# A change to a kernel

A Trainium2 kernel in raw Bass. Each change is traced through the code before it is run; then its result is given, and at the end why.

## The inputs

From the reference program:

~~~python
D_MODEL = 1024
BATCH = 1
SEQ = 256
DEPTH = 2
HEAD_DIM = 64
MIX_WIDTH = D_MODEL
DIFF_WIDTH = MIX_WIDTH // 2
DIFF_HEADS = DIFF_WIDTH // (2 * HEAD_DIM)
SWA_WIDTH = MIX_WIDTH - DIFF_WIDTH
SWA_Q_HEADS = SWA_WIDTH // HEAD_DIM
SWA_KV_HEADS = 2
SWA_GROUP = SWA_Q_HEADS // SWA_KV_HEADS
WINDOW = 128
BLOCK = 128
D_FF = ((8 * D_MODEL // 3 + 127) // 128) * 128
ROPE_THETA = 10000.0
ALPHA = (2.0 * DEPTH) ** 0.25
BETA = (8.0 * DEPTH) ** -0.25
LN_EPS = 1e-5
RMS_EPS = 1e-5
DQ = DIFF_HEADS * 2 * HEAD_DIM
DK = DIFF_HEADS * 2 * HEAD_DIM
DV = DIFF_HEADS * 2 * HEAD_DIM
SQ = SWA_Q_HEADS * HEAD_DIM
SK = SWA_KV_HEADS * HEAD_DIM
SV = SWA_KV_HEADS * HEAD_DIM
IN_COLS = DQ + DK + DV + SQ + SK + SV
CHUNK = 64
D_A = D_MODEL // 2
S5_H = 16
S5_G = D_A // S5_H
S5_P = 64
DT_MIN = 1e-3
DT_MAX = 1e-1
D_B = D_MODEL - D_A
POOL_WINDOWS = (2, 4, 8, 16)
POOL_GROUPS = len(POOL_WINDOWS)
POOL_C = D_B // POOL_GROUPS
SB_HEADS = 16
SB_HEAD_DIM = D_MODEL // SB_HEADS
TOP_K = 2
def setup_inputs(seed=0):
    out = dict(first_inputs(seed))
    for name, value in second_inputs(seed + 1).items():
        if name != "x":
            out[name + "_2"] = value
    return out
def setup_inputs(seed=0):
    import zlib
    import numpy as np
    out = dict(_drawn_inputs(seed))
    spreads = {}
    factors = {'swa_sink': 8.0,
     's5_lambda_re_2': 8.0,
     's5_b_im_2': 2.894,
     's5_c_re_2': 2.69,
     's5_c_im_2': 3.368,
     'ln_ffn_g_2': 3.963}
    for name, (base, spread) in spreads.items():
        noise = np.random.default_rng([zlib.crc32(name.encode()), seed]).standard_normal(out[name].shape)
        drawn = base * np.exp(spread * noise) if base else spread * noise
        out[name] = jnp.asarray(drawn.astype(out[name].dtype))
    for name, factor in factors.items():
        out[name] = (out[name] * factor).astype(out[name].dtype)
    return out
~~~

## The kernel

This version passes the check below. Parts that the changes do not touch are left out, as marked.

~~~python
import math
from contextlib import ExitStack, contextmanager
import numpy as np
import concourse.bass as bass
from concourse import mybir
ALU = mybir.AluOpType
ACT = mybir.ActivationFunctionType
F32 = mybir.dt.float32
F32R = mybir.dt.float32r
I32 = mybir.dt.int32
AX_X = mybir.AxisListType.X
P = 128
T = 256
TT = T // P
D = 1024
KD = D // P
DEPTH = 2
D_FF = ((8 * D // 3 + 127) // 128) * 128
HALF = 256
# ... lines 20 to 25 left out
HD = 64
# ... lines 27 to 29 left out
SWA_Q = 8
WINDOW = 128
N_EXPERTS = 16
# ... lines 33 to 45 left out
PAIR_ROUNDS = (N_EXPERTS // 2 - 2) // 2
# ... lines 47 to 54 left out
SLOTS = 64
# ... lines 56 to 65 left out
WORK_AT = 171968
C_FREQ, C_TIME, C_PAR, C_END = 0, 32, 288, 290
class Tally:
    def __init__(self, engine):
        self.engine, self.n, self.term = engine, {}, {}
    def __call__(self, sem, k=1):
# ... lines 72 to 76 left out
    def loop(self, rounds, per_round):
        start = {id(s): self.n.get(id(s), 0) for s, _ in per_round}
        before = dict(self.n)
        with self.engine.Fori(0, rounds) as i:
            self.term = {id(s): i * k for s, k in per_round}
            yield i
        for s, k in per_round:
            assert self.n.get(id(s), 0) - start[id(s)] == k, (s, k, self.n.get(id(s), 0) - start[id(s)])
            self.n[id(s)] = start[id(s)] + rounds * k
        for key, n in self.n.items():
            assert key in start or n == before.get(key), "a semaphore waited for, but not named"
        self.term = {}
def program(nc, a, out):
    with ExitStack() as ctx:
# ... lines 91 to 94 left out
        def sem(name):
            return ctx.enter_context(nc.semaphore(name))
# ... lines 97 to 106 left out
        ident = sb("ident", [P, P])
# ... lines 108 to 115 left out
        gates = sb("gates", [P, TT, N_EXPERTS])
        small = sb("small", [P, 384])
# ... lines 118 to 121 left out
        before = sb("before", [P, N_EXPERTS, N_EXPERTS])
        half_pi = sb("half_pi", [P, 1])
        position = sb("position", [P, TT], I32)
        work = nc.alloc_sbuf_tensor_at("work", [P, 14336], F32, offset=WORK_AT)
        slot_mem = nc.alloc_sbuf_tensor_at("slot_mem", [P, 12256], F32R, offset=WORK_AT)
# ... lines 127 to 130 left out
        y_pair, h_pair = ([ctx.enter_context(nc.psum_tensor(name, [P, TT, 512], F32)) for name in names]
                          for names in (("y0", "y1"), ("hh",)))
        y_bank = [[y_pair[c][:, t, :] for c in range(2)] for t in range(TT)]
        h_bank = [h_pair[0][:, t, :] for t in range(TT)]
        score = [h_pair[0], y_pair[1]]
        turn_pair = ctx.enter_context(nc.psum_tensor("turn", [P, TT, 512], F32))
        turn_bank = [turn_pair[:, t, :] for t in range(TT)]
# ... lines 138 to 146 left out
        y_half = sem("y_half")
# ... lines 148 to 159 left out
        dve_link = sem("dve_link")
# ... lines 161 to 211 left out
        ple_sig = sem("ple_sig")
        placed = sem("placed")
        overflow_known = sem("overflow_known")
        moe_loaded = [sem(f"moe_loaded{j}") for j in range(MOE_RING)]
        moe_used = [sem(f"moe_used{l}") for l in range(DEPTH)]
        x_mixed = sem("x_mixed")
        moe_out = sem("moe_out")
        slots_ready = [sem(f"slots_ready{l}") for l in range(DEPTH)]
        gathered = [sem(f"gathered{l}") for l in range(DEPTH)]
        xe_ready = [sem(f"xe_ready{l}") for l in range(DEPTH)]
# ... lines 222 to 227 stand in the diff
        down_done = [sem(f"down_done{l}") for l in range(DEPTH)]
        ye_ready = [sem(f"ye_ready{l}") for l in range(DEPTH)]
        block = ctx.enter_context(nc.Block())
        def moe_slot(l, j):
            return (raw, late)[j % 2][(BEFORE_MOE[l] + j // 2) % RAW]
        def wait_used(engine, l, e, i):
            if i % 2 == 0:
                engine.wait_ge(moe_used[l], e * 3 + i // 2 + 1)
            else:
                engine.wait_ge((gate_done, up_done, down_done)[i // 2][l], e + 1)
        @block.sync
        def _(sp):
            def units(at):
                return a["units"][bass.ds(at, 1)].rearrange("o p c -> (o p) c")
# ... lines 242 to 265 left out
            for q in range(BEFORE_MOE[0], BEFORE_MOE[1]):
                if q < BEFORE_MOE[0] + RAW:
                    j = 2 * (q - BEFORE_MOE[0])
                    wait_used(sp, 0, N_EXPERTS - 2 + j // EXPERT_UNITS, j % EXPERT_UNITS)
# ... lines 270 to 277 left out
        def carve(tensor, at, *dims):
            n = int(np.prod(dims))
            v = tensor[:, at:at + n]
            if len(dims) == 1:
                return v
            names = "abcd"[:len(dims)]
            return v.rearrange(f"p ({' '.join(names)}) -> p {' '.join(names)}",
                               **{k: d for k, d in zip(names[1:], dims[1:])})
# ... lines 286 to 303 left out
        after = carve(work, 8192 + 8 * ROW, 2, ROW)
# ... lines 305 to 327 left out
        router_w = carve(params, 784, KD, N_EXPERTS)
        router_b = carve(params, 912, N_EXPERTS)
# ... lines 330 to 333 left out
        minus_lam = carve(small, 0, DEPTH)
        lam_e = carve(small, 2, DEPTH, 2)
        nmax = carve(small, 24, 2, 2)
        neg_diff, diff_sum = (carve(params, at, TT, 2, DIFF_HEADS) for at in (984, 1000))
        neg_swa, swa_sum, sink_e = (carve(params, at, TT, SWA_Q) for at in (1016, 1032, 1048))
        ratio = carve(small, 8, 2, 1)
        ssq = carve(small, 28, TT, DIFF_HEADS)
        srs = carve(small, 36, TT, DIFF_HEADS)
        neg_sink = carve(small, 44, DEPTH, SWA_Q)
        s5v = [carve(small, 64 + 16 * i, 16) for i in range(20)]
        (dt5, ang5, mag5, k5, r5, sin5, cos5, phi5, abs5, lbr, lbi, den, fre, fim, tmpa, tmpb) = s5v[:16]
        ple_gate = carve(work, 0, TT, D)
        r_s = carve(work, 12288, TT, N_EXPERTS)
        r_sel = carve(work, 12320, TT, N_EXPERTS)
        r_two = carve(work, 12352, 8, TT * N_GROUPS)
        r_grp = carve(work, 12416, TT, N_GROUPS)
        r_rank = carve(work, 12424, TT, N_EXPERTS)
        r_sum = carve(work, 12456, TT)
        r_gt = carve(work, 12544, N_EXPERTS, N_EXPERTS)
        r_eq = carve(work, 12800, N_EXPERTS, N_EXPERTS)
        tri = carve(slot_mem, 11776, 2, P)
        chosen = carve(slot_mem, 12160, TT, N_EXPERTS)
        tri_ones = swa_mask[:, 0, :]
        slot_of = carve(small, 64, TT, N_EXPERTS)
        most = carve(small, 98, 1)
# ... lines 359 to 369 stand in the diff
        @block.gpsimd
        def _(pool):
            seen = Tally(pool)
            def link(ins):
                ins.then_inc(pool_link, 1)
                pool.wait_ge(pool_link, seen(pool_link))
            def load(dst, src, to=const_loaded):
                pool.dma_start(dst, src, allow_slow_non_contiguous=True).then_inc(to, 16)
            def load_ln(g, b):
                load(ln_gb[:, 0, :], g.partition_broadcast(P), gb_loaded)
                load(ln_gb[:, 1, :], b.partition_broadcast(P), gb_loaded)
# ... lines 381 to 383 left out
            pool.memset(ident[:, :], 0.0).then_inc(pool_link, 1)
            pool.wait_ge(pool_link, seen(pool_link))
            pool.affine_select(out=ident[:, :], in_=ident[:, :], compare_op=ALU.not_equal, fill=1.0, base=0,
# ... lines 387 to 405 left out
            pool.affine_select(out=before[:, :, :], in_=before[:, :, :], compare_op=ALU.is_gt, fill=0.0, base=0,
                               pattern=[[1, N_EXPERTS], [-1, N_EXPERTS]], channel_multiplier=0).then_inc(const_made, 1)
            def split_low(first, last):
# ... lines 409 to 422 left out
            for l in range(DEPTH):
# ... lines 424 to 429 left out
                pool.tensor_tensor(srs, srs, minus_half[:, 0:1].broadcast_to([P, TT, DIFF_HEADS]), ALU.pow)\
# ... lines 431 to 453 left out
            for i in range(S5_TILES):
# ... lines 455 to 457 left out
                    pool.wait_ge(y_part, seen(y_part))
                for j in range(2):
                    pool.tensor_tensor(n5[b][:, j], s5[:, b], trig[i // 4 % 2][:, j, q:q + 1, :].broadcast_to([P, 2, T]),
                                       ALU.mult).then_inc(st_ready, 1)
            ln_rstd(LN_EPS)
            next_ln(a["ln_ffn_g_2"][0], a["ln_ffn_b_2"][0])
            ln_rstd(LN_EPS)
            next_ln(a["ln_mix_g_2"][1], a["ln_mix_b_2"][1])
            load_p(1)
            split_low(BEFORE_MOE[0] + 4, BEFORE_MOE[0] + STICK_UNITS)
            ln_rstd(LN_EPS)
# ... lines 469 to 474 stand in the diff
            return pe.matmul(dst, left[1], right[0], start=False, stop=stop)
        @block.tensor
        def _(pe):
            seen = Tally(pe)
            n = [0]
            def unit(k):
                s = n[0] % RAW
                n[0] += 1
                pe.wait_ge(lo_ready, seen(lo_ready))
                return [w[s][:, :].rearrange("p (k c) -> p k c", k=k) for w in (hi, lo)]
            def xt_part(k, t):
                return xt_hi[:, k, t * P:(t + 1) * P], xt_lo[:, k, t * P:(t + 1) * P]
            def four(dst, w, u, t, meanwhile=None, first=None, last=None):
                first, last = u == 0 if first is None else first, u == 1 if last is None else last
                for k in range(4):
                    if meanwhile is not None and k == 3:
                        meanwhile()
                    mm = mm3(pe, dst, xt_part(4 * u + k, t), (w[0][:, k], w[1][:, k]), first and k == 0, last and k == 3)
                return mm
            def turn_block(t, b, bank_, src):
                for k in range(4):
                    mm = pe.transpose(turn_bank[bank_][:, k * P:(k + 1) * P],
                                      src[:, t, (4 * b + k) * P:(4 * b + k + 1) * P], ident[:, :])
                mm.then_inc(x_turned, 1)
            def turn_x(t, ready=x_ready):
                for b in range(2):
                    if ready is not None:
                        pe.wait_ge(ready, seen(ready))
                    turn_block(t, b, b, x)
            def turn_pair(r, get):
                if r >= 2:
                    pe.wait_ge(col_ready, seen(col_ready))
                for m in range(2):
                    for t in range(TT):
                        mm = pe.transpose(turn_bank[r % 2][:, m * T + t * P:m * T + (t + 1) * P], get(2 * r + m, t),
                                          ident[:, :])
# ... lines 511 to 538 left out
            def output(halves, cols):
                w = []
                def part(t, at):
# ... lines 542 to 547 left out
                    elif h_ == 1:
                        mm.then_inc(y_half, 1)
# ... lines 550 to 576 left out
            def down(first, last):
                w = unit(2)
                pe.wait_ge(ht_lo_ready, seen(ht_lo_ready))
                for t in range(TT):
                    for c in range(2):
                        mm = half_down(w, t, c, first, last)
                        if t == 0 and last:
                            mm.then_inc(y_half, 1)
                mm.then_inc(unit_used, 1)
            def gated(ready):
# ... lines 587 to 611 left out
                for c in range(2):
                    half_down(final, 0, c, False, True).then_inc(y_half, 1)
                for u in range(2):
                    four(h_bank[1][:, :], gate_up[u], u, 1).then_inc(unit_used, 1)
# ... lines 616 to 619 left out
                half_down(final, 1, 0, False, True).then_inc(y_half, 1)
                half_down(final, 1, 1, False, True).then_inc(unit_used, 1)
            def hybrid(l):
                def scores(i):
# ... lines 624 to 631 left out
                    for c in range(2):
                        rows = slice(HD * c, HD * c + HD)
# ... lines 634 to 676 left out
                def rows(first, last):
# ... lines 678 to 702 left out
                part = output((0, 1), (1, 0))
# ... lines 704 to 721 left out
            def stick_breaking():
                banks = [y_bank[t][c] for t in range(TT) for c in range(2)]
                def scores(p):
# ... lines 725 to 728 left out
                    for at, t, k in ((0, 0, 0), (P + 1, 1, 0), (2 * P + 1, 1, 1)):
# ... lines 730 to 732 left out
                        for c in range(2):
                            rows = slice(HD * c, HD * c + HD)
# ... lines 735 to 763 left out
                part = output((0, 1), (0, 1))
# ... lines 765 to 785 left out
            def s5_and_pool():
# ... lines 787 to 851 left out
                part = output((0, 1), (0, 1))
# ... lines 853 to 855 left out
            def gather(l, p, half, dst):
# ... lines 857 to 861 left out
                mm.then_inc(gathered[l], 1)
            def before_experts(l):
# ... lines 864 to 878 left out
                for u in range(2):
                    four(y_bank[1][0][:, :], w[u], u, 1).then_inc(unit_used, 1)
                last = unit(4)
# ... lines 882 to 891 left out
                last = unit(4)
                for t in range(TT):
                    mm = four(y_bank[t][1][:, :], last, 1, t)
                mm.then_inc(unit_used, 1)
                turn_h(p=True)
                pe.wait_ge(slots_ready[l], seen(slots_ready[l]))
                gather(l, 0, 0, turn_bank[1])
                gather(l, 0, 1, h_bank[1])
                pe.wait_ge(ple_sig, seen(ple_sig, 2 * TT))
                down(True, True)
            def experts(l):
                pe.wait_ge(overflow_known, l + 1)
                pe.wait_ge(xe_ready[l], seen(xe_ready[l], 2))
# ... lines 905 to 916 left out
            def gathered_experts(l):
                gate_bank, up_bank, xe_bank, ye_bank = h_bank[0], h_bank[1], turn_bank[0], turn_bank[1]
                def project(e, p, i, dst, done):
                    b = e % 2
                    for u in range(2):
                        w = moe_unit(l, e, i + u, 4)
                        for k in range(4):
                            for c in range(2):
                                rows = slice(SLOTS * c, SLOTS * c + SLOTS)
                                mm = pe.matmul(dst[rows, 0:HALF], xe[:, p, 4 * u + k, b * SLOTS:(b + 1) * SLOTS],
                                               w[:, k, c * HALF:(c + 1) * HALF], start=u == 0 and k == 0,
                                               stop=u == 1 and k == 3)
                        if u == 0:
                            mm.then_inc(moe_used[l], 1)
                    mm.then_inc(done, 1)
                def turn_expert(e):
# ... lines 933 to 939 stand in the diff
                def down_expert(e):
                    b = e % 2
                    pe.wait_ge(turned_ready[l], seen(turned_ready[l]))
                    for u in range(2):
                        w = moe_unit(l, e, 4 + u, 2)
                        for k in range(2):
                            left = turned[:, b, k * P + u * SLOTS:k * P + (u + 1) * SLOTS]
                            for c in range(2):
                                mm = pe.matmul(ye_bank[SLOTS * c:SLOTS * c + SLOTS, :], left, w[:, k, c * 512:(c + 1) * 512],
                                               start=u == 0 and k == 0, stop=u == 1 and k == 1)
# ... lines 950 to 972 stand in the diff
                            pe.wait_ge(slots_ready[l], seen(slots_ready[l]))
                        else:
                            pe.wait_ge(xe_ready[l], seen.ahead(xe_ready[l], 1))
                        gather(l, 1 - p, b, xe_bank)
                    turn_expert(e)
                    if first and b == 1:
                        pe.wait_ge(tile_taken, seen(tile_taken, TT))
                    if not (first and b == 0):
# ... lines 981 to 994 stand in the diff
                def expert(e, first=False, last=False):
                    for g in range(2):
                        for u in range(2):
                            w = moe_unit(l, e, 2 * g + u, 4)
                            for t in range(TT):
                                for k in range(4):
                                    for part in (xt_hi, xt_lo):
                                        mm = pe.matmul(banks[g][t][:, :], part[:, 4 * u + k, t * P:(t + 1) * P].bitcast(F32),
                                                       w[:, k, :], start=u == 0 and k == 0 and part is xt_hi,
                                                       stop=u == 1 and k == 3 and part is xt_lo)
                            if u == 0:
                                mm.then_inc(moe_used[l], 1)
                        mm.then_inc((gate_done, up_done)[g][l], 1)
                    pe.wait_ge(he_ready[l], seen(he_ready[l]))
                    for t in range(TT):
                        for k in range(4):
                            mm = pe.transpose(h_bank[k // 2][:, k % 2 * T + t * P:k % 2 * T + (t + 1) * P],
                                              he_all[:, t, k * P:(k + 1) * P], ident[:, :])
                    mm.then_inc(he_turned[l], 1)
                    pe.wait_ge(turned_ready[l], seen(turned_ready[l]))
                    if first:
                        pe.wait_ge(tile_taken, seen(tile_taken, TT))
                    w = [moe_unit(l, e, 4 + u, 2) for u in range(2)]
                    for t in range(TT):
                        for c in range(2):
                            for k in range(4):
                                mm = pe.matmul(y_bank[t][c][:, :], turned_all[:, k, t * P:(t + 1) * P],
                                               w[k // 2][:, k % 2, c * 512:(c + 1) * 512], start=first and k == 0,
                                               stop=last and k == 3)
                                if t == 1 and c == 1 and k == 1:
                                    mm.then_inc(moe_used[l], 1)
                            if t == 0 and last:
                                mm.then_inc(y_half, 1)
                    mm.then_inc(down_done[l], 1)
                for e in range(2):
                    expert(e, first=e == 0)
                with seen.loop(N_EXPERTS // 2 - 2, [(s, 16) for s in moe_loaded] + [(he_ready[l], 2), (turned_ready[l], 2)]):
# ... lines 1032 to 1035 left out
                pe.wait_ge(down_done[l], N_EXPERTS)
                pe.transpose(turn_bank[0][:, 0:P], ident[:, :], ident[:, :]).then_inc(moe_out, 1)
# ... lines 1038 to 1051 left out
        def _(act):
            seen = Tally(act)
            n = [0]
            def link(ins):
                ins.then_inc(act_link, 1)
                act.wait_ge(act_link, seen(act_link))
            base = [0]
            def split(times=1):
                for _ in range(times):
                    r = n[0] % RAW
                    act.wait_ge(unit_loaded[r], seen(unit_loaded[r], 32))
                    act.activation(hi[r][:, :], raw[r][:, :], ACT.Copy).then_inc(hi_ready, 1)
# ... lines 1064 to 1071 left out
            def gated(aside=()):
                def silu(t):
                    act.activation(gate_act[:, t], h_bank[t][:, 0:HALF], ACT.Silu).then_inc(gate_ready, 1)
# ... lines 1075 to 1083 left out
                def high_half(t, bank_):
                    act.wait_ge(h_turned, seen(h_turned))
                    act.activation(ht_hi[:, :, t * P:(t + 1) * P], bank_[:, 0:2 * P].rearrange("p (k c) -> p k c", k=2),
                                   ACT.Copy).then_inc(ht_hi_ready, 1)
# ... lines 1088 to 1148 left out
            def hybrid(l):
# ... lines 1150 to 1158 left out
                def exps(i):
# ... lines 1160 to 1165 left out
                    for c in range(2):
                        head = i // 2 if i < 8 else 2 * ((i - 8) // 2) + c
                        neg, total = (neg_diff[:, b, c], diff_sum[:, b, c]) if i < 8 else (neg_swa[:, b], swa_sum[:, b])
                        ins = act.activation(e1[:, b, c], score[b][:, c, 0:T], ACT.Exp, bias=neg[:, head:head + 1],
                                             accum_out=total[:, head:head + 1])
                    ins.then_inc(exp_ready, 1)
                def copies(i):
                    act.wait_ge(prob_turned, 16 * l + i + 1)
                    act.activation(pt1[:, i % 2, 0:T], turn_bank[i % 2][:, 0:T], ACT.Copy).then_inc(pt_ready, 1)
# ... lines 1175 to 1188 left out
            def stick_breaking():
# ... lines 1190 to 1202 left out
                def copies(p):
                    act.wait_ge(prob_turned, seen(prob_turned))
                    act.activation(wt2[:, p % 2], turn_pair[:, :, 0:3 * P], ACT.Copy).then_inc(pt_ready, 1)
# ... lines 1206 to 1232 left out
            def s5_parameters():
                act.activation(rw_hi[:, :, :], router_w, ACT.Copy).then_inc(rw_hi_ready, 1)
# ... lines 1235 to 1241 left out
            def s5_and_pool():
# ... lines 1243 to 1264 left out
                for b in range(2):
                    act.activation(ab_t[:, 4 + 2 * b:6 + 2 * b, :], y_bank[1][b][:, :].rearrange("p (g t) -> p g t", g=2),
                                   ACT.Copy).then_inc(pooled_ready, 1)
                sines_of(1)
                act.wait_ge(pool_mixed, 1)
                for g in range(4):
                    ins = act.activation(xt_hi[:, 4 + g, :], turn_bank[g // 2][:, (g % 2) * T:(g % 2 + 1) * T], ACT.Copy,
                                         scale=pool_scale[:, g:g + 1])
                ins.then_inc(xt_hi_ready, 1)
# ... lines 1274 to 1277 left out
                def rest(c):
# ... lines 1279 to 1281 left out
                    act.activation(xt_hi[:, c, :], y5[:, c], ACT.Copy).then_inc(xt_hi_ready, 1)
# ... lines 1283 to 1296 left out
                for b in range(2):
                    act.wait_ge(s5_dve, seen(s5_dve))
                    act.activation(xt_hi[:, 2 * b:2 * b + 2, :], y5[:, 2 * b:2 * b + 2], ACT.Copy).then_inc(xt_hi_ready, 1)
# ... lines 1300 to 1303 left out
            def before_experts(l):
                def scores(t):
                    act.wait_ge(routed, seen(routed))
                    act.activation(r_s[:, t], h_bank[t][:, 0:N_EXPERTS], ACT.Sigmoid).then_inc(route_sig, 1)
# ... lines 1308 to 1312 left out
                for j in range(2):
                    wait_units(2 * j + 2)
                    for t in range(TT):
                        act.activation(ple_gate[:, t, j * 512:(j + 1) * 512], y_bank[t][j][:, :], ACT.Sigmoid)\
# ... lines 1317 to 1319 left out
                act.activation(ht_hi[:, :, :].rearrange("p k t -> p (k t)"), turn_bank[0][:, :], ACT.Copy)\
                    .then_inc(ht_hi_ready, 1)
                copy_xe(l, 0, 0, turn_bank[1])
                copy_xe(l, 0, 1, h_bank[1])
                stage_done(PLE_UNITS)
            def copy_xe(l, p, half, src):
                act.wait_ge(gathered[l], seen(gathered[l]))
                act.activation(xe[:, p, 4 * half:4 * half + 4, :], src[:, :].rearrange("p (k c) -> p k c", k=4), ACT.Copy)\
                    .then_inc(xe_ready[l], 1)
            def experts(l):
# ... lines 1330 to 1335 left out
                    whole_experts(l)
                if l < DEPTH - 1:
                    for m in range(RAW // 2):
                        wait_used(act, l, N_EXPERTS - 2, 2 * m + 1)
                        split()
                    for i in range(EXPERT_UNITS):
                        wait_used(act, l, N_EXPERTS - 1, i)
            def gathered_experts(l):
                def expert(b, p, next_=True):
                    act.wait_ge(gate_done[l], seen(gate_done[l]))
                    act.activation(silu[:, b], h_bank[0][:, 0:HALF], ACT.Silu).then_inc(silu_ready[l], 1)
# ... lines 1347 to 1356 stand in the diff
                for b in range(2):
                    expert(b, 1, next_=False)
            def whole_experts(l):
                with seen.loop(N_EXPERTS, [(gate_done[l], 1), (he_turned[l], 1)]):
                    act.wait_ge(gate_done[l], seen(gate_done[l]))
                    for t, src in enumerate((h_bank[0], turn_bank[1])):
                        ins = act.activation(silu_all[:, t], src[:, :], ACT.Silu)
                    ins.then_inc(silu_ready[l], 1)
                    act.wait_ge(he_turned[l], seen(he_turned[l]))
                    for g in range(2):
                        ins = act.activation(turned_all[:, 2 * g:2 * g + 2, :],
                                             h_bank[g][:, :].rearrange("p (k t) -> p k t", k=2), ACT.Copy)
                    ins.then_inc(turned_ready[l], 1)
# ... lines 1370 to 1387 left out
        def _(dve):
            seen = Tally(dve)
            n = [0]
            def link(ins):
                ins.then_inc(dve_link, 1)
                dve.wait_ge(dve_link, seen(dve_link))
# ... lines 1394 to 1414 left out
            def low_half(t, bank_):
                dve.wait_ge(ht_hi_ready, seen(ht_hi_ready))
                at = (slice(None), slice(None), slice(t * P, (t + 1) * P))
                dve.tensor_tensor(ht_lo[at], bank_[:, 0:2 * P].rearrange("p (k c) -> p k c", k=2), ht_hi[at].bitcast(F32),
                                  ALU.subtract).then_inc(ht_lo_ready, 1)
            def gated(k, aside=()):
                def product(t):
                    dve.wait_ge(gate_ready, seen(gate_ready))
                    dve.tensor_tensor(h[:, t], h_bank[t][:, HALF:2 * HALF], gate_act[:, t], ALU.mult).then_inc(h_ready, 1)
# ... lines 1424 to 1452 left out
                norm_tile(0, k, 2 * ALPHA, x_ready, [lambda: dve.wait_ge(y_half, seen(y_half))] * 2)
# ... lines 1454 to 1456 left out
                norm_tile(1, k, 2 * ALPHA, x_ready, [lambda: dve.wait_ge(y_half, seen(y_half)),
                                                     lambda: wait_units(FF_UNITS)])
                base[0] += FF_UNITS
            def matrix_norm(k, units, cols=(0, 1)):
                norm_tile(0, k, ALPHA, x_ready, [lambda: dve.wait_ge(y_half, seen(y_half))] * 2, cols)
# ... lines 1462 to 1464 left out
            def norm_tile(t, k, coef, done, waits, cols=(0, 1)):
                for n_, c in enumerate(cols):
                    waits[n_]()
                    v = x[:, t, c * 512:(c + 1) * 512]
                    dve.scalar_tensor_tensor(out=v, in0=v, scalar=coef, in1=y_bank[t][c][:, :],
                                             op0=ALU.mult, op1=ALU.add).then_inc(dve_link, 1)
                    dve.wait_ge(dve_link, seen(dve_link, 1 + n_))
                    dve.bn_stats(stats[:, t, c, :], x[:, t, c * 512:(c + 1) * 512]).then_inc(dve_link, 1)
                dve.wait_ge(dve_link, seen(dve_link))
# ... lines 1474 to 1483 left out
            def low_block(t, b, bank_):
                dve.wait_ge(xt_hi_ready, seen(xt_hi_ready))
                at = (slice(None), slice(4 * b, 4 * b + 4), slice(t * P, (t + 1) * P))
                dve.tensor_tensor(xt_lo[at], turn_bank[bank_][:, :].rearrange("p (k t) -> p k t", k=4),
                                  xt_hi[at].bitcast(F32), ALU.subtract).then_inc(xt_lo_ready, 1)
# ... lines 1489 to 1523 left out
            def rotate(l, j, t, src, heads, dsts):
# ... lines 1525 to 1530 left out
                dve.tensor_tensor(by_sin[:, :, 0:32], src[:, :, 32:64], sin[:, :, 0:32], ALU.mult).then_inc(dve_link, 1)
                dve.tensor_tensor(by_sin[:, :, 32:64], src[:, :, 0:32], sin[:, :, 32:64], ALU.mult).then_inc(dve_link, 1)
                dve.tensor_tensor(by_cos, src, cos, ALU.mult).then_inc(tile_taken, 1)
                dve.wait_ge(dve_link, seen(dve_link, 2))
                dve.wait_ge(tile_taken, seen(tile_taken))
                for dst in dsts:
                    ins = dve.tensor_tensor(dst, by_cos, by_sin, ALU.add)
                ins.then_inc(row_ready, 1)
            def hybrid(l):
                low_xt(1)
                for j in range(4):
# ... lines 1542 to 1544 left out
                    for t in range(TT):
# ... lines 1546 to 1549 left out
                        else:
                            link(dve.tensor_copy(v1[:, t, 512:640], bank_[:, P:2 * P]))
                            twice = qk[:, t, 1536:1792].rearrange("p (h two d) -> p two h d", h=2, two=2)
                            rotate(l, j, t, bank_[:, 0:P].rearrange("p (h d) -> p h d", h=2), 2, [twice[:, 0], twice[:, 1]])
                seen(row_ready, 4 * TT)
                def values():
                    wait_units(9)
                    for t in range(TT):
                        dve.tensor_copy(v1[:, t, 0:512], y_bank[t][0][:, :]).then_inc(tile_taken, 1)
# ... lines 1559 to 1592 left out
                def sub_norm(t):
                    if t == 0:
                        dve.wait_ge(sub_rstd, seen(sub_rstd))
                    for d in range(DIFF_HEADS):
                        v = mix[:, t, d * P:(d + 1) * P]
                        ins = dve.scalar_tensor_tensor(out=v, in0=v, scalar=srs[:, t, d:d + 1], in1=sub_g[:, l],
                                                       op0=ALU.mult, op1=ALU.mult)
                    ins.then_inc(mix_ready, 1)
                def copies(i):
                    dve.wait_ge(prob_turned, 16 * l + i + 1)
                    dve.tensor_copy(pt1[:, i % 2, :], turn_bank[i % 2][:, :]).then_inc(swa_pt, 1)
# ... lines 1604 to 1618 left out
                rows = sink[:, l].rearrange("p (o h) -> p o h", o=1).broadcast_to([P, TT, SWA_Q])
                dve.tensor_tensor(sink_e, neg_swa, rows, ALU.add).then_inc(sink_ready, 1)
# ... lines 1621 to 1637 left out
            def stick_breaking():
                link(dve.memset(fresh, 0.0))
                for at in (P, ROW - 1):
                    ins = dve.memset(fresh[:, :, at:at + 1], 1.0)
# ... lines 1642 to 1653 left out
                def low_bank(b):
                    dve.wait_ge(xt_hi_ready, seen(xt_hi_ready))
                    dve.tensor_tensor(xt_lo[:, 2 * b:2 * b + 2, :],
                                      y_bank[b // 2][b % 2][:, :].rearrange("p (k t) -> p k t", k=2),
                                      xt_hi[:, 2 * b:2 * b + 2, :].bitcast(F32), ALU.subtract).then_inc(xt_lo_ready, 1)
                for j in range(6):
# ... lines 1660 to 1664 left out
                    for t in range(TT):
                        if j < 4:
                            dve.tensor_copy(qk_row[:, j % 2, t], y_bank[t][j % 2][:, :]).then_inc(row_ready, 1)
# ... lines 1668 to 1680 left out
            def s5_parameters():
# ... lines 1682 to 1698 left out
                for f, (u, v), op in ((fre, (lam_re, lam_im), ALU.add), (fim, (lam_im, lam_re), ALU.subtract)):
                    link(dve.tensor_tensor(tmpa, lbr, u, ALU.mult))
                    link(dve.tensor_tensor(tmpb, lbi, v, ALU.mult))
                    first, second = (tmpa, tmpb) if op is ALU.add else (tmpb, tmpa)
                    link(dve.tensor_tensor(f, first, second, op))
                    link(dve.tensor_tensor(f, f, den, ALU.mult))
            def s5_matrices():
# ... lines 1706 to 1709 left out
                for ri in range(2):
# ... lines 1711 to 1716 left out
                    for g in range(2):
                        ins = dve.tensor_scalar(c_wide[:, ri, :, P5 * g:P5 * g + P5], c_nat[:, ri], parity[:, g:g + 1],
                                                None, ALU.mult)
                        ins.then_inc(wide_ready, 1)
            def s5_and_pool():
                def angles_of(c):
# ... lines 1723 to 1726 left out
                    dve.tensor_tensor(th[:, 0], th[:, 0], th[:, 1], ALU.subtract).then_inc(turns_ready, 1)
                low_xt(1)
                for j in range(2):
# ... lines 1730 to 1734 left out
                    for t in range(TT):
                        dve.tensor_copy(ab_row[:, t, j * 512:(j + 1) * 512], y_bank[t][j][:, :]).then_inc(row_ready, 1)
# ... lines 1737 to 1753 left out
                for c in range(4):
# ... lines 1755 to 1757 left out
                    if c == 1:
                        dve.wait_ge(xt_hi_ready, seen(xt_hi_ready))
                        for g in range(4):
                            ins = dve.scalar_tensor_tensor(out=xt_lo[:, 4 + g, :],
# ... lines 1762 to 1764 left out
                        ins.then_inc(xt_lo_ready, 1)
                    for q in range(4):
# ... lines 1767 to 1771 left out
                        for j in range(2):
                            dve.tensor_tensor(m5[:, j], bu, trig[c % 2][:, j, q:q + 1, :].broadcast_to([P, 2, T]), ALU.mult)\
                                .then_inc(dve_link, 1)
                        dve.wait_ge(dve_link, seen(dve_link, 2))
                        dve.tensor_tensor(m5[:, 0, 0], m5[:, 0, 0], m5[:, 1, 1], ALU.add).then_inc(dve_link, 1)
                        dve.tensor_tensor(m5[:, 0, 1], m5[:, 0, 1], m5[:, 1, 0], ALU.subtract).then_inc(dve_link, 1)
                        dve.wait_ge(dve_link, seen(dve_link, 2))
                        if i >= 2:
                            dve.wait_ge(st_ready, 2 * (i - 1))
                        for ri in range(2):
                            ins = dve.tensor_tensor_scan(s5[:, i % 2, ri], mag5[:, i:i + 1].broadcast_to([P, T]),
                                                         m5[:, 0, ri], 0.0, ALU.mult, ALU.add)
                        ins.then_inc(scan_ready, 1)
# ... lines 1785 to 1802 left out
            def before_experts(l):
# ... lines 1804 to 1807 left out
                dve.tensor_copy(tri.rearrange("p a c -> p (a c)"), tri_ones).then_inc(dve_link, 1)
                dve.wait_ge(dve_link, seen(dve_link))
# ... lines 1810 to 1813 left out
                for i, (u, v, op) in enumerate(((0, 1, ALU.max), (0, 1, ALU.min), (2, 3, ALU.max), (2, 3, ALU.min))):
                    dve.tensor_tensor(r_two[:, i], four[:, :, u], four[:, :, v], op).then_inc(dve_link, 1)
                dve.wait_ge(dve_link, seen(dve_link, 4))
                dve.tensor_tensor(r_two[:, 4], r_two[:, 0], r_two[:, 2], ALU.max).then_inc(dve_link, 1)
                dve.tensor_tensor(r_two[:, 5], r_two[:, 0], r_two[:, 2], ALU.min).then_inc(dve_link, 1)
                dve.tensor_tensor(r_two[:, 6], r_two[:, 1], r_two[:, 3], ALU.max).then_inc(dve_link, 1)
                dve.wait_ge(dve_link, seen(dve_link, 3))
# ... lines 1821 to 1823 left out
                def rank(values, t, n_values, dst):
# ... lines 1825 to 1827 left out
                    dve.tensor_tensor(g, others, mine, ALU.is_gt).then_inc(dve_link, 1)
                    dve.tensor_tensor(q, others, mine, ALU.is_equal).then_inc(dve_link, 1)
                    dve.wait_ge(dve_link, seen(dve_link, 2))
# ... lines 1831 to 1833 left out
                for t in range(TT):
# ... lines 1835 to 1845 left out
                    ins = dve.tensor_scalar(gates[:, t], r_rank[:, t], r_sum[:, t:t + 1], None, ALU.mult)
                    if t == TT - 1:
                        ins.then_inc(gates_ready, 1)
# ... lines 1849 to 1853 left out
                dve.tensor_scalar(slot_of, h_bank[0][:, 0:TT * N_EXPERTS].rearrange("p (t e) -> p t e", t=TT), ELSEWHERE,
                                  None, ALU.add).then_inc(dve_link, 1)
                link(dve.tensor_reduce(most, h_bank[0][:, TT * N_EXPERTS:(TT + 1) * N_EXPERTS], AX_X, ALU.max))
                dve.wait_ge(dve_link, seen(dve_link))
                dve.tensor_scalar(overflow[:, :], most, SLOTS + 0.5, None, ALU.is_gt).then_inc(overflow_known, 1)
                pick_slots(l, 0, 0)
                low_h()
                for t in range(TT):
                    if t == 0:
                        dve.wait_ge(y_half, seen(y_half, 2))
                    else:
                        wait_units(PLE_UNITS)
                    for c in range(2):
                        at = slice(c * 512, (c + 1) * 512)
                        ins = dve.tensor_tensor(ple_gate[:, t, at], y_bank[t][c][:, :], ple_gate[:, t, at], ALU.mult)
                        if c == 0:
                            link(ins)
                    ins.then_inc(tile_taken, 1)
                    dve.wait_ge(tile_taken, seen(tile_taken))
                base[0] += PLE_UNITS
            def experts(l):
                dve.wait_ge(overflow_known, l + 1)
                before, first = dict(seen.n), n[0]
                with dve.If(dve.value_load(overflow[0:1, 0:1], min_val=0, max_val=1) == 0):
                    gathered_experts(l)
                seen.n, n[0] = dict(before), first
# ... lines 1880 to 1882 left out
                        split()
                dve.wait_ge(x_mixed, seen(x_mixed, TT))
                done = x_ready if l < DEPTH - 1 else x_final
                norm_tile(0, 7 + 2 * l, 1.0, done, [lambda: dve.wait_ge(y_half, seen(y_half))] * 2)
                if l < DEPTH - 1:
                    split()
                    low_xt(0)
                norm_tile(1, 7 + 2 * l, 1.0, done, [lambda: dve.wait_ge(moe_out, l + 1)] * 2)
                if l < DEPTH - 1:
                    split_to(3)
            def mix_input():
# ... lines 1894 to 1901 stand in the diff
                        ins = dve.tensor_scalar(pick[:, p, t, b * SLOTS:(b + 1) * SLOTS], slot_row,
                                                column(slot_of, t, e + b), None, ALU.is_equal)
                ins.then_inc(slots_ready[l], 1)
            def gathered_experts(l):
# ... lines 1906 to 1927 stand in the diff
                for b in range(2):
                    expert(N_EXPERTS - 2 + b, b, 1, next_=False)
            def whole_experts(l):
                mix_input()
                with seen.loop(N_EXPERTS, [(silu_ready[l], 1), (up_done[l], 1)]) as e:
                    dve.wait_ge(silu_ready[l], seen(silu_ready[l]))
                    dve.wait_ge(up_done[l], seen(up_done[l]))
                    for t, up in enumerate((h_bank[1], turn_bank[0])):
                        ins = dve.scalar_tensor_tensor(out=he_all[:, t], in0=up[:, :], scalar=column(gates, t, e),
                                                       in1=silu_all[:, t], op0=ALU.mult, op1=ALU.mult)
                    ins.then_inc(he_ready[l], 1)
# ... lines 1939 to 1963 left out
def packed_units(a):
    def matrix(w, r0, rows, c0, cols):
        k = rows // P
        return w[r0:r0 + rows, c0:c0 + cols].reshape(k, P, cols).transpose(1, 0, 2).reshape(P, k * cols)
    def pair(v, w, u, c0, w0):
        both = [m[512 * u:512 * u + 512, c:c + HALF].reshape(4, P, HALF) for m, c in ((v, c0), (w, w0))]
        return np.concatenate(both, axis=2).transpose(1, 0, 2).reshape(P, UNIT)
# ... lines 1971 to 2040 left out
~~~

## The check

Each version is built for the chip and then run in the instruction-level simulator with its race detector on. The run must end, and the outputs must be finite and agree with the reference within bounds. A version can fail by a data race, a semaphore race, a deadlock, NaN or inf, wrong values, a read of memory that it has not written, or a refusal by the build. The simulator fills memory that was never written with NaN and refuses most reads of bytes that still belong to an earlier tile.

## Change 1, to the kernel above

~~~diff
--- before.py
+++ after.py
@@ -222,6 +222,8 @@
         gate_done = [sem(f"gate_done{l}") for l in range(DEPTH)]
         up_done = [sem(f"up_done{l}") for l in range(DEPTH)]
         silu_ready = [sem(f"silu_ready{l}") for l in range(DEPTH)]
+        twice_ready = [sem(f"twice_ready{l}") for l in range(DEPTH)]
+        ye_high = [sem(f"ye_high{l}") for l in range(DEPTH)]
         he_ready = [sem(f"he_ready{l}") for l in range(DEPTH)]
         he_turned = [sem(f"he_turned{l}") for l in range(DEPTH)]
         turned_ready = [sem(f"turned_ready{l}") for l in range(DEPTH)]
@@ -359,11 +361,14 @@
         slot_row = time_row[:, 0:SLOTS]
         xe = carve(work, 2048, 2, KD, 2 * SLOTS)
         pick = carve(work, 4096, 2, TT, 2 * SLOTS)
-        weighted = carve(work, 4608, 2, TT, 2 * SLOTS)
+        twice = carve(work, 4608, 2, TT, 2 * SLOTS)
         silu = carve(work, 5120, 2, HALF)
         he = carve(work, 5632, 2, HALF)
-        turned = carve(work, 6144, 2, 512)
-        ye = carve(work, 7168, 2, 512)
+        turned = carve(work, 6144, 2, HALF)
+        back = carve(slot_mem, 6656, 2, T)
+        ye_hi = carve(slot_mem, 7168, 2, 512)
+        ye_lo = carve(slot_mem, 8192, 2, 512)
+        gate_of = carve(small, 100, 2, 1)
         silu_all = carve(work, 8192, TT, D_EXPERT)
         he_all = carve(work, 9216, TT, D_EXPERT)
         turned_all = carve(work, 10240, 4, T)
@@ -469,6 +474,8 @@
             next_ln(a["ln_ffn_g_2"][1], a["ln_ffn_b_2"][1])
             ln_rstd(LN_EPS)
             pool.wait_ge(gb_loaded, 2 * 16 * 10)
+        def column(table, t, e):
+            return table[:, t, e:e + 1] if isinstance(e, int) else table[:, t, bass.ds(e, 1)]
         def mm3(pe, dst, left, right, start, stop):
             pe.matmul(dst, left[0], right[0], start=start, stop=False)
             pe.matmul(dst, left[0], right[1], start=False, stop=False)
@@ -933,7 +940,7 @@
                     b = e % 2
                     pe.wait_ge(he_ready[l], seen(he_ready[l]))
                     for t in range(TT):
-                        pe.transpose(gate_bank[:, HALF + t * P:HALF + (t + 1) * P], weighted[:, b, t, :], ident[:, :])
+                        pe.transpose(gate_bank[:, HALF + t * P:HALF + (t + 1) * P], twice[:, b, t, :], ident[:, :])
                     for k in range(2):
                         mm = pe.transpose(gate_bank[:, k * P:(k + 1) * P], he[:, b, k * P:(k + 1) * P], ident[:, :])
                     mm.then_inc(he_turned[l], 1)
@@ -950,23 +957,31 @@
                         if u == 0:
                             mm.then_inc(moe_used[l], 1)
                     mm.then_inc(down_done[l], 1)
+                def gate_slots(e, gate):
+                    b = e % 2
+                    pe.wait_ge(twice_ready[l], seen(twice_ready[l]))
+                    for t in range(TT):
+                        pe.matmul(up_bank[:, HALF:HALF + 1], twice[:, b, t, :], column(gates, t, gate), start=t == 0,
+                                  stop=t == TT - 1)
                 def scatter(e, first, last):
                     b = e % 2
                     pe.wait_ge(ye_ready[l], seen(ye_ready[l]))
                     for t in range(TT):
-                        for c in range(2):
-                            rows = slice(SLOTS * c, SLOTS * c + SLOTS)
-                            mm = pe.matmul(y_bank[t][c][:, :], turned[rows, b, HALF + t * P:HALF + (t + 1) * P],
-                                           ye[rows, b, :], start=first, stop=last)
-                            if t == 0 and last:
-                                mm.then_inc(y_half, 1)
+                        for part in (ye_hi, ye_lo):
+                            for c in range(2):
+                                rows = slice(SLOTS * c, SLOTS * c + SLOTS)
+                                mm = pe.matmul(y_bank[t][c][:, :], back[rows, b, t * P:(t + 1) * P], part[rows, b, :],
+                                               start=first and part is ye_hi, stop=last and part is ye_lo)
+                                if t == 0 and last and part is ye_lo:
+                                    mm.then_inc(y_half, 1)
                     if last:
                         mm.then_inc(moe_out, 1)
-                def expert(e, p, first=False, next_=True):
+                def expert(e, p, gate, first=False, next_=True):
                     b = e % 2
                     if b == 0 and not first:
                         pe.wait_ge(xe_ready[l], seen(xe_ready[l], 2))
                     project(e, p, 0, gate_bank, gate_done[l])
+                    gate_slots(e, gate)
                     project(e, p, 2, up_bank, up_done[l])
                     if next_:
                         if b == 0:
@@ -981,14 +996,15 @@
                         scatter(e - 1, first and b == 1, False)
                     down_expert(e)
                 for b in range(2):
-                    expert(b, 0, first=True)
+                    expert(b, 0, b, first=True)
                 with seen.loop(PAIR_ROUNDS, [(s, 32) for s in moe_loaded] + [
-                        (slots_ready[l], 2), (xe_ready[l], 4), (he_ready[l], 4), (turned_ready[l], 4), (ye_ready[l], 4)]):
+                        (slots_ready[l], 2), (xe_ready[l], 4), (he_ready[l], 4), (turned_ready[l], 4), (ye_ready[l], 4),
+                        (twice_ready[l], 4)]) as i:
                     for p in (1, 0):
                         for b in range(2):
-                            expert(b + 2, p)
+                            expert(b + 2, p, 4 * i + (4 - 2 * p + b))
                 for b in range(2):
-                    expert(N_EXPERTS - 2 + b, 1, next_=False)
+                    expert(N_EXPERTS - 2 + b, 1, N_EXPERTS - 2 + b, next_=False)
                 scatter(N_EXPERTS - 1, False, True)
             def whole_experts(l):
                 banks = [(h_bank[0], turn_bank[1]), (h_bank[1], turn_bank[0])]
@@ -1347,10 +1363,13 @@
                     if next_:
                         copy_xe(l, 1 - p, b, turn_bank[0])
                     act.wait_ge(he_turned[l], seen(he_turned[l]))
-                    act.activation(turned[:, b, :], h_bank[0][:, :], ACT.Copy).then_inc(turned_ready[l], 1)
+                    act.activation(turned[:, b, :], h_bank[0][:, 0:HALF], ACT.Copy).then_inc(turned_ready[l], 1)
+                    act.activation(back[:, b, :], h_bank[0][:, HALF:2 * HALF], ACT.Copy)
+                    act.wait_ge(down_done[l], seen(down_done[l]))
+                    act.activation(ye_hi[:, b, :], turn_bank[1][:, :], ACT.Copy).then_inc(ye_high[l], 1)
                 for b in range(2):
                     expert(b, 0)
-                with seen.loop(PAIR_ROUNDS, [(gate_done[l], 4), (gathered[l], 4), (he_turned[l], 4)]):
+                with seen.loop(PAIR_ROUNDS, [(gate_done[l], 4), (gathered[l], 4), (he_turned[l], 4), (down_done[l], 4)]):
                     for p in (1, 0):
                         for b in range(2):
                             expert(b, p)
@@ -1894,8 +1913,6 @@
                 for t in range(TT):
                     dve.scalar_tensor_tensor(out=x[:, t, :], in0=x[:, t, :], scalar=ALPHA, in1=ple_gate[:, t, :],
                                              op0=ALU.mult, op1=ALU.add).then_inc(x_mixed, 1)
-            def column(table, t, e):
-                return table[:, t, e:e + 1] if isinstance(e, int) else table[:, t, bass.ds(e, 1)]
             def pick_slots(l, e, p):
                 for b in range(2):
                     for t in range(TT):
@@ -1906,22 +1923,27 @@
                 def expert(e, b, p, next_=True):
                     if b == 0 and next_:
                         pick_slots(l, e + 2, 1 - p)
-                    twice = slot_row.rearrange("p (o s) -> p o s", o=1).broadcast_to([P, 2, SLOTS])
+                    both = slot_row.rearrange("p (o s) -> p o s", o=1).broadcast_to([P, 2, SLOTS])
                     for t in range(TT):
-                        dve.tensor_scalar(weighted[:, b, t, :].rearrange("p (c s) -> p c s", c=2), twice, column(slot_of, t, e), column(gates, t, e),
-                                          ALU.is_equal, ALU.mult)
+                        ins = dve.tensor_scalar(twice[:, b, t, :].rearrange("p (c s) -> p c s", c=2), both,
+                                                column(slot_of, t, e), None, ALU.is_equal)
+                    ins.then_inc(twice_ready[l], 1)
                     dve.wait_ge(silu_ready[l], seen(silu_ready[l]))
                     dve.wait_ge(up_done[l], seen(up_done[l]))
-                    dve.tensor_tensor(he[:, b], h_bank[1][:, 0:HALF], silu[:, b], ALU.mult).then_inc(he_ready[l], 1)
+                    dve.tensor_copy(gate_of[:, b], h_bank[1][:, HALF:HALF + 1]).then_inc(dve_link, 1)
+                    dve.wait_ge(dve_link, seen(dve_link))
+                    dve.scalar_tensor_tensor(out=he[:, b], in0=h_bank[1][:, 0:HALF], scalar=gate_of[:, b], in1=silu[:, b],
+                                             op0=ALU.mult, op1=ALU.mult).then_inc(he_ready[l], 1)
                     if b == 1 and not next_:
                         mix_input()
                         if l < DEPTH - 1:
                             split()
-                    dve.wait_ge(down_done[l], seen(down_done[l]))
-                    dve.tensor_copy(ye[:, b, :], turn_bank[1][:, :]).then_inc(ye_ready[l], 1)
+                    dve.wait_ge(ye_high[l], seen(ye_high[l]))
+                    dve.tensor_tensor(ye_lo[:, b, :], turn_bank[1][:, :], ye_hi[:, b, :].bitcast(F32), ALU.subtract)\
+                        .then_inc(ye_ready[l], 1)
                 for b in range(2):
                     expert(b, b, 0)
-                with seen.loop(PAIR_ROUNDS, [(silu_ready[l], 4), (up_done[l], 4), (down_done[l], 4)]) as i:
+                with seen.loop(PAIR_ROUNDS, [(silu_ready[l], 4), (up_done[l], 4), (ye_high[l], 4), (dve_link, 4)]) as i:
                     for p in (1, 0):
                         for b in range(2):
                             expert(4 * i + (4 - 2 * p + b), b, p)
~~~

### Trace

1. Diff, in order.
 - New per-layer semaphores `twice_ready` and `ye_high`.
 - `weighted` becomes `twice` (unweighted); `turned` shrinks to [2, 256] at 6144; `back` 6656, `ye_hi` 7168 and `ye_lo` 8192 lie in `slot_mem`; `gate_of` sits at `small` 100.
 - `column` moves out to the outer scope.
 - PE: `turn_expert` transposes `twice`; new `gate_slots` writes column 256 of `up_bank`; `scatter` uses `back` with `ye_hi`/`ye_lo`; `expert` takes a `gate` index; the loop names `twice_ready`.
 - ACT: the bank copy is split into `turned` and `back`, then a wait on `down_done` and a copy to `ye_hi`.
 - DVE: one-hot `twice`, `gate_of` copy linked through `dve_link`, gated `he`, `ye_lo` subtraction; the loop names `ye_high` and `dve_link`.

2. Layout in 4-byte columns. `twice` 4608 to 5120, `silu` to 5632, `he` 5632 to 6144, `turned` 6144 to 6656, `back` 6656 to 7168, `ye_hi` 7168 to 8192, `ye_lo` 8192 to 9216. `work` and `slot_mem` share one offset, so the columns agree; nothing overlaps inside the gathered path. `silu_all` at 8192 belongs to the other branch. `gate_of` takes 100 and 101, past `slot_of` (64 to 96) and `most` (98). It lies within `mag5`'s range 96 to 112, but so does `most`, so that range is already given up at this stage. The layout closes.

3. Indices and counts. `PAIR_ROUNDS` = (8 - 2) // 2 = 3. PE gate for p=1 is 4i+2+b, for p=0 it is 4i+4+b: trip 0 gives 2,3,4,5; trip 1 gives 6 to 9; trip 2 gives 10 to 13; the tail gives 14, 15. DVE uses the same expression `4 * i + (4 - 2 * p + b)`. Each round makes four `twice_ready`, `ye_high`, `down_done` and `dve_link` waits, matching the named 4s. The assertion in `Tally.loop` holds.

4. Do the operands suit their engines? `gate_slots` multiplies fp32 `twice` (K=128 tokens, 128 columns) by an fp32 [128, 1] column of `gates`, accumulating over two tiles with `start=t == 0`. The result per slot is the gate, duplicated in both 64-row halves. The next `project` into `up_bank` uses `start` again, which by the Trainium skill's PSUM page clears bits in the bank but not data, so the finished gate stays readable. `he[:, b]` is then scaled by a [128, 1] scalar in SBUF. The one-hot `back` and the high/low split keep the arithmetic equivalent: the gate multiplies before the down projection, which is linear.

5. Is `up_bank` still being read when `gate_slots(e+1)` writes it? `turn_expert(e)` waits for `he_ready`, which follows both the `gate_of` copy and the `he` product. That order holds. `twice` slot b is rewritten by expert e+2 after DVE has passed `ye_high` and the later `silu_ready`/`up_done`; PE's transposes of it precede `he_turned(e)`, which ACT waits for before `ye_hi`. That also holds.

6. `ye_bank`: PE increments `down_done`, ACT copies to `ye_hi`, increments `ye_high`, DVE subtracts, increments `ye_ready`; `scatter(e)` waits for it before `down_expert(e+1)` writes the bank. Ordered, and `ye_high` also follows the `back` copy on ACT, so scatter's read of `back` is covered.

7. Is `gate_bank` free when the next expert projects into it? Formerly one ACT copy read the whole of `h_bank[0]` and incremented `turned_ready`. Now:
 `act.activation(turned[:, b, :], h_bank[0][:, 0:HALF], ACT.Copy).then_inc(turned_ready[l], 1)`
 `act.activation(back[:, b, :], h_bank[0][:, HALF:2 * HALF], ACT.Copy)`
 The second copy has no increment. PE waits for `turned_ready` in `down_expert(e)`, runs its matmuls, then enters `expert(e+1)` and `project(..., 0, gate_bank, ...)`. For e=0 to e=1, b=1 takes no `xe_ready` wait. For b=0 that wait is met by `copy_xe`, which ACT issues before the `back` copy. `ye_ready(e)`, which would cover `back`, is waited for only in the later `scatter`. `twice_ready(e+1)` comes after the gate projection. So PE's write to `h_bank[0]` columns 0 to 255 is unordered with ACT's read of columns 256 to 511 of the same bank and quadrants. The Trainium skill's PSUM page says a TensorE write and a ScalarE read in one bank × quadrant collide even at disjoint columns. In time, several fp32 matmuls lie between, so an actual overlap is unlikely, but nothing orders the pair.

8. `dve_link` across the branches. DVE `experts(l)` takes `before, first = dict(seen.n), n[0]`, runs `gathered_experts` under `If`, then `seen.n, n[0] = dict(before), first`. The tally then continues with the other branch. The gathered branch now adds `dve_link` increments: 2 + 12 + 2 = 16. The printed `whole_experts` has none inside its loop, and its loop list, `silu_ready` and `up_done`, would fail the assertion if a `dve_link` wait were there. Lines 1880 to 1882 are left out, but the diff does not alter them, and the code before the change had balanced branches.

9. Numbers for that: with `dve_link` at V on entry and the gathered branch taken, the counter stands 16 above what the tally believes afterwards. `norm_tile(0, ...)` issues `scalar_tensor_tensor` on `x` with `.then_inc(dve_link, 1)`, waits for tally+1, which is already exceeded, and issues `bn_stats` reading the same `x`. The wait passes before the write ends. The Trainium skill's VectorE page states that program order and the drain do not make a same-engine read after write safe. Later `link` waits stay 16 behind too, and layer 1 adds 16 more.

10. Could the surplus be avoided by the overflow branch? `SLOTS` is 64 while 256 tokens × 2 over 16 experts averages 32, so the gathered branch is the likely one; the router's real load cannot be computed here. If it runs, step 9 is met on every schedule.

11. Weighing. Step 7's `gate_bank` pair comes first in program order, as an unordered bank access. Step 9 is a certain loss of the protection around VectorE's dependent accesses after the gathered branch. Either leads to a data race; wrong numbers could follow but would be reported later. The forecast is a data race.

Verdict before the run: it fails with a data race (chance of passing: 4 in 100).

### Result

The version failed with a data race.

~~~text
PsumBankConflict: PSUM bank conflict (core 0): PE WRITE(hh) and the earlier Activation READ(hh) both use PSUM bank 4, partitions 0-31, and nothing orders them: the earlier instruction is Activation instruction #508 and engine PE is only synchronized with Activation instructions through #507.
Prior Instruction I-9593 : ACT Activation out=[dt.float32r@slot_mem_50_set+6656:[[12256, 128], [1, 256]]] in=[dt.float32@hh_set+256:[[1024, 128], [1, 256]], 0, 1, 0] func=ActivationFunctionType.Copy 
Current Instruction I-5341 :  PE Matmult wait:S[moe_loaded6]>=16 out=[dt.float32@hh_set:[[1024, 64], [1, 256]]] in=[dt.float32@raw1_set:[[2048, 128], [1, 256]], dt.float32@work_49_set+2112:[[14336, 128], [1, 64]]] start_tensor_calc=True stop_tensor_calc=False tile_size=(128, 64) tile_position=(0, 0) 
~~~

## Trying a fix

Step 7 found this: Activation #508 is the `back` copy of `hh` columns 256 on; `turned_ready` covers #507, while PE's first gate matmul rewrites bank 4. The increment must follow both reads. Step 9's surplus needs a per-layer semaphore instead of `dve_link`.

~~~diff
--- before.py
+++ after.py
@@ -225,4 +225,5 @@
         twice_ready = [sem(f"twice_ready{l}") for l in range(DEPTH)]
         ye_high = [sem(f"ye_high{l}") for l in range(DEPTH)]
+        gate_taken = [sem(f"gate_taken{l}") for l in range(DEPTH)]
         he_ready = [sem(f"he_ready{l}") for l in range(DEPTH)]
         he_turned = [sem(f"he_turned{l}") for l in range(DEPTH)]
@@ -1364,6 +1365,6 @@
                         copy_xe(l, 1 - p, b, turn_bank[0])
                     act.wait_ge(he_turned[l], seen(he_turned[l]))
+                    act.activation(back[:, b, :], h_bank[0][:, HALF:2 * HALF], ACT.Copy)
                     act.activation(turned[:, b, :], h_bank[0][:, 0:HALF], ACT.Copy).then_inc(turned_ready[l], 1)
-                    act.activation(back[:, b, :], h_bank[0][:, HALF:2 * HALF], ACT.Copy)
                     act.wait_ge(down_done[l], seen(down_done[l]))
                     act.activation(ye_hi[:, b, :], turn_bank[1][:, :], ACT.Copy).then_inc(ye_high[l], 1)
@@ -1931,6 +1932,6 @@
                     dve.wait_ge(silu_ready[l], seen(silu_ready[l]))
                     dve.wait_ge(up_done[l], seen(up_done[l]))
-                    dve.tensor_copy(gate_of[:, b], h_bank[1][:, HALF:HALF + 1]).then_inc(dve_link, 1)
-                    dve.wait_ge(dve_link, seen(dve_link))
+                    dve.tensor_copy(gate_of[:, b], h_bank[1][:, HALF:HALF + 1]).then_inc(gate_taken[l], 1)
+                    dve.wait_ge(gate_taken[l], seen(gate_taken[l]))
                     dve.scalar_tensor_tensor(out=he[:, b], in0=h_bank[1][:, 0:HALF], scalar=gate_of[:, b], in1=silu[:, b],
                                              op0=ALU.mult, op1=ALU.mult).then_inc(he_ready[l], 1)
@@ -1944,5 +1945,5 @@
                 for b in range(2):
                     expert(b, b, 0)
-                with seen.loop(PAIR_ROUNDS, [(silu_ready[l], 4), (up_done[l], 4), (ye_high[l], 4), (dve_link, 4)]) as i:
+                with seen.loop(PAIR_ROUNDS, [(silu_ready[l], 4), (up_done[l], 4), (ye_high[l], 4), (gate_taken[l], 4)]) as i:
                     for p in (1, 0):
                         for b in range(2):
~~~

With `back` copied first, the `turned_ready` increment on the later ACT copy covers both reads before PE leaves `down_expert`. `gate_taken[l]` counts 2 + 12 + 2 inside one layer's branch, so restoring the tally leaves `dve_link` exact for `norm_tile`. The risks are two more semaphores against the 256 on the core, of which some are reserved, and faults in the looped experts that the first stop hid. The other recounted orders close, so a pass is likely. Chance of passing: 85 in 100.

The patched version passed the check.

The pass confirms that signalling on the later ACT copy orders both reads of `h_bank[0]` before PE's next write; the patched version was not run on a chip. The patch cures the fault and keeps the change whole. `down_expert`'s matmuls now wait for the `back` copy too. The `gate_taken` hunks had no run of their own, and the surplus they remove rests partly on left-out lines: likely, not proven.

## Why change 1 failed

The rule is the Trainium skill's PSUM page on bank collisions: a TensorE write and a ScalarE read of one bank × quadrant must be ordered, whatever columns they touch. Before the change, one ACT copy read the whole bank and carried the `turned_ready` increment itself, so PE's wait covered every column. An overlap on a chip would raise `PSUM_COLLISION` and mostly give the read wrong data, but `down_expert`'s matmuls lie between, and whether the two overlap in time on a chip was not tested; step 7's "unlikely" is a guess.

The trace in hindsight. Step 7 decided it and names the reported pair, first met between experts 0 and 1.

Its remark that the b=0 wait is met by `copy_xe`, issued before the `back` copy, holds. The last such `copy_xe` belongs to the previous expert, b=1, and precedes that expert's `back` copy, so the exposure stands there as well.

Steps 8 to 10 predict a second fault: 16 extra `dve_link` increments in the gathered branch, which the tally drops when it is reset. The patched version counts that link on `gate_taken[l]`, so it lacks this fault. The first run stopped earlier, so the effect of the surplus was never seen. Step 8 leaned on lines left out: that the other branch adds no matching increments is likely, not shown, so step 11's "certain loss" says more than the printed lines prove.

To carry over. When one PSUM evacuation copy is split in two, check that the next TensorE write to that bank × quadrant is ordered after both reads, by one signal on the later read if both copies run on one engine, or by a wait that covers each, because a matmul into other columns there still conflicts.
